# A change to a kernel

A Trainium2 kernel in Tile. Each change is traced through the code before it is run; then its result is given, and at the end why.

## The inputs

From the reference program:

~~~python
D_MODEL = 1024
BATCH = 1
SEQ = 1024
DEPTH = 1
HEAD_DIM = 64
NSA_HEADS = 8
NSA_KV = 2
NSA_REP = NSA_HEADS // NSA_KV
RWKV_HEADS = 8
NSA_WIDTH = NSA_HEADS * HEAD_DIM
RWKV_WIDTH = RWKV_HEADS * HEAD_DIM
MIX_WIDTH = NSA_WIDTH + RWKV_WIDTH
KV_WIDTH = NSA_KV * HEAD_DIM
ROPE_DIM = HEAD_DIM // 4
ROPE_THETA = 500000.0
CMP_BLOCK = 32
CMP_STRIDE = 16
CMP_HIDDEN = 256
SEL_BLOCK = 64
SEL_TOPK = 8
WINDOW = 512
Q_BLOCK = 128
DECAY_RANK = 64
ICLR_RANK = 64
RWKV_SHIFT_WIDTH = 3 * RWKV_WIDTH + DECAY_RANK + ICLR_RANK
IN_SIZES = (NSA_WIDTH, KV_WIDTH, KV_WIDTH, KV_WIDTH, KV_WIDTH, KV_WIDTH, KV_WIDTH,
            3 * NSA_HEADS, NSA_WIDTH, RWKV_SHIFT_WIDTH, RWKV_WIDTH)
IN_WIDTH = sum(IN_SIZES)
SCALE = HEAD_DIM ** -0.5
RMS_EPS = 1e-6
GN_EPS = 64e-5
NEG_INF = -1e30
FORCE_BONUS = 1e3
kernel_name = "hymba_nsa_rwkv7_hybrid"
_drawn_inputs = setup_inputs
def setup_inputs(seed: int = 0) -> dict:
    key = jax.random.key(seed)
    ks = jax.random.split(key, 24)
    f32 = jnp.float32
    def nrm(k, shape, scale):
        return jax.random.normal(k, shape, f32) * scale
    L = DEPTH
    return {
        "x": nrm(ks[0], (BATCH, SEQ, D_MODEL), 1.0),
        "norm_g": 1.0 + nrm(ks[1], (L, D_MODEL), 0.05),
        "w_in": nrm(ks[2], (L, D_MODEL, IN_WIDTH), D_MODEL ** -0.5),
        "cmp_pos_k": nrm(ks[3], (L, CMP_BLOCK, HEAD_DIM), 0.1),
        "cmp_w1_k": nrm(ks[4], (L, CMP_BLOCK * HEAD_DIM, CMP_HIDDEN), (CMP_BLOCK * HEAD_DIM) ** -0.5),
        "cmp_w2_k": nrm(ks[5], (L, CMP_HIDDEN, HEAD_DIM), CMP_HIDDEN ** -0.5),
        "cmp_pos_v": nrm(ks[6], (L, CMP_BLOCK, HEAD_DIM), 0.1),
        "cmp_w1_v": nrm(ks[7], (L, CMP_BLOCK * HEAD_DIM, CMP_HIDDEN), (CMP_BLOCK * HEAD_DIM) ** -0.5),
        "cmp_w2_v": nrm(ks[8], (L, CMP_HIDDEN, HEAD_DIM), CMP_HIDDEN ** -0.5),
        "shift_mu": jax.random.uniform(ks[9], (L, RWKV_SHIFT_WIDTH), f32),
        "decay_w0": jax.random.uniform(ks[10], (L, RWKV_WIDTH), f32, -4.0, 1.0),
        "decay_up": nrm(ks[11], (L, DECAY_RANK, RWKV_WIDTH), 0.1 * DECAY_RANK ** -0.5),
        "iclr_a0": nrm(ks[12], (L, RWKV_WIDTH), 0.5),
        "iclr_up": nrm(ks[13], (L, ICLR_RANK, RWKV_WIDTH), 0.5 * ICLR_RANK ** -0.5),
        "k_k": 0.85 + nrm(ks[14], (L, RWKV_WIDTH), 0.05),
        "k_a": 1.0 + nrm(ks[15], (L, RWKV_WIDTH), 0.05),
        "r_k": nrm(ks[16], (L, RWKV_WIDTH), 0.1),
        "gn_w": 1.0 + nrm(ks[17], (L, RWKV_WIDTH), 0.05),
        "gn_b": nrm(ks[18], (L, RWKV_WIDTH), 0.02),
        "w_out": nrm(ks[19], (L, MIX_WIDTH, D_MODEL), MIX_WIDTH ** -0.5),
        "final_g": 1.0 + nrm(ks[20], (D_MODEL,), 0.05),
    }
def setup_inputs(seed=0):
    import zlib
    import numpy as np
    out = dict(_drawn_inputs(seed))
    spreads = {}
    factors = {'cmp_pos_k': 8.0,
     'cmp_w1_k': 3.713,
     'cmp_w2_k': 3.753,
     'cmp_pos_v': 6.011,
     'decay_up': 8.0,
     'k_k': 6.378,
     'k_a': 2.952,
     'gn_w': 3.099,
     'gn_b': 7.681}
    for name, (base, spread) in spreads.items():
        noise = np.random.default_rng([zlib.crc32(name.encode()), seed]).standard_normal(out[name].shape)
        drawn = base * np.exp(spread * noise) if base else spread * noise
        out[name] = __import__('jax').numpy.asarray(drawn.astype(out[name].dtype))
    for name, factor in factors.items():
        out[name] = (out[name] * factor).astype(out[name].dtype)
    return out
~~~

## The kernel

This version passes the check below. Parts that the changes do not touch are left out, as marked.

~~~python
import math
from contextlib import ExitStack
import numpy as np
import concourse.bass as bass
import concourse.tile as tile
from concourse import mybir
from concourse.masks import make_identity
FT = mybir.dt.float32
FR = mybir.dt.float32r
BF = mybir.dt.bfloat16
I32 = mybir.dt.int32
AF = mybir.ActivationFunctionType
OP = mybir.AluOpType
# ... lines 14 to 16 left out
S = 1024
D = 1024
# ... lines 19 to 23 left out
def shape_constants():
# ... lines 25 to 28 left out
    inv = f32(500000.0) ** (-np.arange(half, dtype=f32) / f32(half))
# ... lines 30 to 63 left out
def trunk_kernel(ctx, tc, x, norm_g, w_in, cmp_pos_k, cmp_w1_k, cmp_w2_k, cmp_pos_v, cmp_w1_v,
# ... lines 65 to 67 left out
    V, A, G, T = nc.vector, nc.scalar, nc.gpsimd, nc.tensor
    def plain(a):
        return a.bitcast(FT) if a.dtype == FR else a
    def dma(o, i):
        return nc.sync.dma_start(plain(o), plain(i))
# ... lines 73 to 75 left out
    def pool(stack, name, side=None, space=None, bufs=1):
        kw = dict(name=name, bufs=bufs, reuse_waits="tile")
# ... lines 78 to 81 left out
        return stack.enter_context(tc.tile_pool(**kw))
    const = ctx.enter_context(tc.tile_pool(name="const", bufs=1, side="left"))
    small = ctx.enter_context(tc.tile_pool(name="small", bufs=2, side="left"))
    dram = ctx.enter_context(tc.tile_pool(name="dram", bufs=1, space=DRAM))
    proj_stack, start_stack, rwkv_stack, elem_stack = (ExitStack() for _ in range(4))
    pj = pool(proj_stack, "pj", "left")
# ... lines 88 to 90 left out
    def st(dt=FT, name="st"):
        return pj.tile([128, 512], dt, tag="st", name=name, bufs=3)
    def mm(o, l, r, start=True, stop=True):
        return T.matmul(o, l, r, start=start, stop=stop)
# ... lines 95 to 155 left out
        V.tensor_scalar(ii, v.bitcast(I32), 1, None, op0=OP.arith_shift_right)
# ... lines 157 to 173 left out
    dQ = dram.tile([512, S], FT, name="dQ")
    dU = dram.tile([128, 3, 512], FR, name="dU")
    dG = dram.tile([2, 40, S], FR, name="dG")
    dQH = dram.tile([512, S], FR, name="dQH")
    dQL = dram.tile([512, S], FR, name="dQL")
    dKH = [dram.tile([128, S], FR, name=f"dKH{b}") for b in range(2)]
    dKL = [dram.tile([128, S], FR, name=f"dKL{b}") for b in range(2)]
    dKC = [dram.tile([128, S], FT, name=f"dKC{b}") for b in range(2)]
    dKF = [dram.tile([128, S], FT, name=f"dKF{b}") for b in range(2)]
# ... lines 183 to 190 left out
    wv = w_in.rearrange("l (k p) c -> p (l k) c", p=128)
    gt = const.tile([128, 8, 24], FT, name="gt")
    def start_stage():
        sp = pool(start_stack, "start", "right")
# ... lines 195 to 201 left out
        wh, wl = [], []
        raws = []
        for q in range(4):
            dma(xts[q + 1], xr[q + 1])
            raw = sp.tile([128, 2, 280], FT, name=f"vr{q}")
# ... lines 207 to 215 left out
        for raw in raws:
# ... lines 217 to 223 left out
        for t in range(8):
            xt = xts[t]
# ... lines 226 to 241 left out
            pv = p.rearrange("p (k t) -> p k t", t=128)
            A.activation(hh[half][:, :, o], pv, AF.Copy)
            V.tensor_tensor(hl[half][:, :, o], pv, hh[half][:, :, o].bitcast(FT), op=OP.subtract)
        for t in range(8):
            half, o = t // 4, slice((t % 4) * 128, (t % 4) * 128 + 128)
            if t == 5:
                prepare_constants(prow)
                G.tensor_copy(pair01, pair)
            p = psJ("pv")
            for k in range(8):
                a, b = hh[half][:, k, o], hl[half][:, k, o]
                mm(p[:, :280], a, wh[k], start=(k == 0), stop=False)
                mm(p[:, :280], b, wh[k], start=False, stop=False)
                mm(p[:, :280], a, wl[k], start=False, stop=(k == 7))
            vs_ = st()
            A.activation(vs_[:, 0:256], p[:, 0:256], AF.Copy)
# ... lines 258 to 260 left out
        V.tensor_scalar(gt, gt, 0.5, 0.5, op0=OP.mult, op1=OP.add)
        up = sp.tile([128, 3, 512], FR, name="up")
        for i in range(2):
            A.activation(up[:, i, :], ups[i], AF.Copy)
            r = slice(i * 64, i * 64 + 64)
            G.tensor_tensor(up[r, 2, :], ups[i][r], up[r, i, :].bitcast(FT), op=OP.subtract)
        dma(dU, up)
        ar_ = sp.tile([40, 2, S], FT, name="augr")
        dma(ar_, aug.rearrange("b p t -> p b t"))
# ... lines 270 to 291 stand in the diff
                for k in range(8):
                    wh, wl = (t[:, k % 4, :] for t in self.w[k // 4])
                    a, b = hh[half][:, k, :], hl[half][:, k, :]
                    mm(p, wh, a, start=(k == 0), stop=False)
                    yield
                    mm(p, wl, a, start=False, stop=False)
                    yield
                    mm(p, wh, b, start=False, stop=(k == 7))
                    if k == 7:
                        self.use(p, half)
# ... lines 302 to 320 stand in the diff
        def through(self, name):
            last = [g.name for g in self.groups].index(name)
            while self.at < last or (self.at == last and self.gen is not None):
                self.step(1)
    def shifted(i, outs):
        last = []
        def use(p, half):
            mt = pj.tile([128, 513], FT, tag="mt", name="mt", bufs=1)
            if half == 0:
                G.memset(mt[:, 0:1], 0.0)
            else:
                G.tensor_copy(mt[:, 0:1], last[0])
            A.activation(mt[:, 1:513], p, AF.Copy, scale=mu(i))
            if half == 0:
                last.append(small.tile([128, 1], FT, tag="last", name="last"))
                G.tensor_copy(last[0], mt[:, 512:513])
            V.scalar_tensor_tensor(outs[half], p, omm(i), mt[:, 0:512], op0=OP.mult, op1=OP.add)
        return use
    wS = pj.tile([128, S], FR, name="wS")
    aS = pj.tile([128, S], FR, name="aS")
    up_f = {}
    state = [None]
    HP = [slice(0, 64), slice(64, 128)]
    OP_ = [slice(64, 128), slice(0, 64)]
    def r2(name, bufs, shape=(128, 512), dt=FT):
        return rw.tile(list(shape), dt, tag=name, name=name, bufs=bufs)
    def e2(name, bufs, shape=(128, 512)):
        return re.tile(list(shape), FT, tag=name, name=name, bufs=bufs)
    def s2t():
        return e2("s2", 5)
    def psb1(tag, bufs=1):
        return lambda name: rps.tile([128, 512], FT, tag=tag, name=name, bufs=bufs)
    psE, psB, psN, psC, psY = psb1("E"), psb1("B", 2), psb1("N"), psb1("C"), psb1("Y")
    def v3(t, n=64):
        return t.rearrange("p (c t) -> p c t", t=n)
    FI = (slice(0, 256), slice(256, 512))
    def wkv_load(n):
        fp, qd = n // 4, n % 4
        ts_ = slice(qd * 256, qd * 256 + 256)
        rkv = [e2("mix" + "rkv"[i], 2) for i in range(3)]
        for i in range(3):
            dma(rkv[i].rearrange("p (f t) -> p f t", f=2),
                dM[i].rearrange("f p t -> p f t")[:, 2 * fp:2 * fp + 2, ts_])
        if qd == 0:
            up_f[fp] = rw.tile([128, 3, 256], FR, tag="up", name="up", bufs=1)
            dma(up_f[fp], dU[:, :, fp * 256:fp * 256 + 256])
        U[n] = dict(rkv=rkv)
    def wkv_elementwise(n):
        fp, qd = n // 4, n % 4
        r, k, v = U[n]["rkv"]
        hs = slice(qd * 256, qd * 256 + 256)
        up = up_f[fp]
        sq = s2t()
        for fi in range(2):
            A.activation(sq[:, FI[fi]], k[:, FI[fi]], AF.Square, scale=kkc(2 * fp + fi))
        p = psE("pss")
        for c in range(4):
# ... lines 378 to 383 stand in the diff
        p = psE("pw")
        for fi in range(2):
            fs = slice(fi * 128, fi * 128 + 128)
            mm(p[:, FI[fi]], up[:, 0, fs], wS[:, hs], stop=False)
            mm(p[:, FI[fi]], up[0:64, 2, fs], wS[0:64, hs], start=False)
        cum = s2t()
        for fi in range(2):
# ... lines 391 to 401 stand in the diff
            mm(p[:, FI[fi]], up[:, 1, fs], aS[:, hs], stop=False)
            mm(p[:, FI[fi]], up[64:128, 2, fs], aS[64:128, hs], start=False)
        th = s2t()
        for fi in range(2):
            A.activation(th[:, FI[fi]], p[:, FI[fi]], AF.Tanh, bias=ha0(2 * fp + fi), scale=0.5)
        yield
        pn = psE("pn")
        for c in range(4):
            T.transpose(pn[:, c * 128:(c + 1) * 128], rn[:, c * 128:(c + 1) * 128], ident)
        kkn = s2t()
        for fi in range(2):
            V.scalar_tensor_tensor(kkn[:, FI[fi]], k[:, FI[fi]], kkc(2 * fp + fi), pn[:, FI[fi]],
# ... lines 414 to 438 stand in the diff
        U[n].update(ar=ar, bk=bk, PC=PC, v=v, dg=dg)
        yield
        p = psE("pbon")
        mm(p, ones2, rk)
        sv = s2t()
        V.tensor_tensor(sv, p, v, op=OP.mult)
        dma(dS[n], sv)
        yield
    def wkv_products(n):
        u = U[n]
        ar, bk, v = u["ar"], u["bk"], u["v"]
        g = [r2(f"g{e}", 3, (128, 8, 2, 64)) for e in range(2)]
        cr = r2("cr", 1, (128, 8, 32))
        dA = dram.tile([2, 2, 8, 32, 32], FT, tag="dA", name="dA", bufs=2)
        dT = dram.tile([2, 2, 8, 32, 32], FT, tag="dT", name="dT", bufs=2)
        for q in range(2):
            p = [psB("pp"), psB("pp")]
            for c in range(4):
                for e in range(2):
                    l = bk[HP[e], q * 4 + c, e:e + 2, :].rearrange("p a t -> p (a t)")
                    mm(p[e][:, c * 128:(c + 1) * 128], l, ar[HP[e], q * 4 + c, :, :])
# ... lines 460 to 465 left out
        V.tensor_tensor(b2, b2, u["PC"].unsqueeze(2).to_broadcast([128, 8, 128]), op=OP.mult)
        b3 = bk[64:128, :, 2, :]
        G.tensor_tensor(b3, b3, u["PC"][64:128].unsqueeze(2).to_broadcast([64, 8, 64]), op=OP.mult)
# ... lines 469 to 479 left out
        tmp = r2("ltmp", 1, (128, 80))
        tt = r2("tt", 2, (128, 8, 64))
        yield
        for e in range(2):
            G.memset(tt[e * 64 + 32:e * 64 + 64, :, 0:32], 0.0)
        for j in range(31):
            m, n = j // 4 + 1, 31 - j
            tv = tmp[:, :m * n].rearrange("p (m n) -> p m n", n=n)
            G.tensor_tensor(tv, la[:, j:j + 1, j + 1:].to_broadcast([128, m, n]),
                            lt[:, :m, j:j + 1].to_broadcast([128, m, n]), op=OP.mult)
            G.tensor_tensor(lt[:, :m, j + 1:], lt[:, :m, j + 1:], tv, op=OP.add)
# ... lines 491 to 497 left out
                    dT[e, b].rearrange("c s t -> s c t"))
        u.update(g=g, tt=tt, cr=cr)
        yield
    def wkv_values(n):
        u = U[n]
# ... lines 503 to 508 stand in the diff
                T.transpose(p[e][:, c * 64:(c + 1) * 64],
                            bk[HP[e], c, e:e + 2, :].rearrange("p a t -> p (a t)"), ident[HP[e], HP[e]])
        for e in range(2):
            A.activation(bt[e].rearrange("p a b -> p (a b)"), p[e], AF.Copy)
        yield
        p = psB("pvt")
        for c in range(8):
            for e in range(2):
                mm(p[OP_[e], c * 64:(c + 1) * 64], v[HP[e], c * 64:(c + 1) * 64], center[HP[e], HP[e]])
        for e in range(2):
            A.activation(x1[e][OP_[e]].rearrange("p a b -> p (a b)"), p[OP_[e]], AF.Copy)
        u.update(x1=x1, bt=bt)
        yield
    def wkv_inverse(n):
        u = U[n]
        tt, cr = u["tt"], u["cr"]
        t11 = r2("t11", 1, (128, 8, 32))
        for e in range(2):
            rows = slice(e * 64, e * 64 + 32)
            V.transpose(t11[rows], tt[rows, :, 0:32])
        yield
        p = psN("px")
        for c in range(8):
            for e in range(2):
                rows, orow = slice(e * 64, e * 64 + 32), slice(e * 64 + 32, e * 64 + 64)
                mm(p[orow, c * 32:(c + 1) * 32], cr[rows, c, :], t11[rows, c, :])
        xs = t11
        for e in range(2):
            orow = slice(e * 64 + 32, e * 64 + 64)
            A.activation(xs[orow].rearrange("p a b -> p (a b)"), p[orow, :256], AF.Copy)
        yield
        p = psN("pt12")
        for c in range(8):
            for e in range(2):
                rows, orow = slice(e * 64, e * 64 + 32), slice(e * 64 + 32, e * 64 + 64)
                mm(p[rows, c * 32:(c + 1) * 32], xs[orow, c, :], tt[orow, c, 32:64])
        for e in range(2):
            rows = slice(e * 64, e * 64 + 32)
            V.tensor_copy(tt[rows, :, 32:64], p[rows, :256].rearrange("p (c t) -> p c t", t=32))
        yield
    def wkv_chain(n):
# ... lines 550 to 558 stand in the diff
            pc = psC("pc")
            pv = pc[:, 0:384].rearrange("p (f w) -> p f w", w=192)
            z = small.tile([128, 2, 64], FT, tag="z", name="z", bufs=1)
            sl = (c, 4 + c)
            for fi, e in pairs:
                mm(pv[HP[e], fi, 0:64], g[e][:, sl[fi], 0, :], x1[e][:, sl[fi], :])
            V.tensor_copy(z, pv[:, :, 0:64])
            for fi, e in pairs:
                o = slice(sl[fi] * 64, sl[fi] * 64 + 64)
                mm(py[HP[e], o], x1[e][HP[e], sl[fi], :], ar[HP[e], sl[fi], 1, :], start=(fi == 0),
                   stop=False)
            yield
            for fi, e in pairs:
                mm(pv[HP[e], fi, 64:128], tt[HP[e], sl[fi], :], z[HP[e], fi, :])
            to, at_ = (x1, c + 1) if c < 3 else (U[n + 1]["x1"], 0) if qd < 3 else (None, 0)
            if to:
                for fi, e in pairs:
                    mm(pv[HP[e], fi, 128:192], dg[HP[e], sl[fi], :], x1[e][HP[e], sl[fi], :],
                       start=(fi == 0), stop=False)
            V.tensor_copy(x1[0][HP[0], c:8:4, :], pv[HP[0], :, 64:128])
            A.activation(x1[1][HP[1], c:8:4, :], pv[HP[1], :, 64:128], AF.Copy)
            yield
            if to:
                for fi, e in pairs:
                    mm(pv[HP[e], fi, 128:192], bt[e][:, sl[fi], :], x1[e][:, sl[fi], :],
                       start=False, stop=(fi == 1))
                V.tensor_copy(to[0][HP[0], at_:8:4, :], pv[HP[0], :, 128:192])
                A.activation(to[1][HP[1], at_:8:4, :], pv[HP[1], :, 128:192], AF.Copy)
            for fi, e in pairs:
                o = slice(sl[fi] * 64, sl[fi] * 64 + 64)
                mm(py[HP[e], o], x1[e][:, sl[fi], :], g[e][:, sl[fi], 1, :], start=False,
                   stop=(fi == 1))
            if c == 3:
                sq, y = r2("nq", 1), r2("ny", 1)
                A.activation(sq, py, AF.Square)
                for fi in range(2):
                    A.activation(y[:, FI[fi]], py[:, FI[fi]], AF.Copy, scale=gnw(2 * fp + fi))
                u.update(sq=sq, y=y)
            yield
    def wkv_norm(n):
        u = U[n]
        fp, qd, sq, y = n // 4, n % 4, u["sq"], u["y"]
        p = psN("pvar")
        for c in range(4):
# ... lines 603 to 608 stand in the diff
        pn = psN("pyn")
        for c in range(4):
            T.transpose(pn[:, c * 128:(c + 1) * 128], rs[:, c * 128:(c + 1) * 128], ident)
        sv = r2("nq", 1)
        dma(sv, dS[n])
        V.tensor_tensor(y, y, pn, op=OP.mult)
        for fi in range(2):
            V.scalar_tensor_tensor(y[:, FI[fi]], y[:, FI[fi]], gnb(2 * fp + fi), sv[:, FI[fi]],
                                   op0=OP.add, op1=OP.add)
        dma(dY.rearrange("f p t -> p f t")[:, 2 * fp:2 * fp + 2, qd * 256:qd * 256 + 256],
            y.rearrange("p (f t) -> p f t", f=2))
        yield
    def silu2(dst):
        def use(p, half):
            o = st(name="silu")
            A.activation(o, p, AF.Tanh, scale=0.5)
            V.scalar_tensor_tensor(o, o, 1.0, p, op0=OP.add, op1=OP.mult)
            dma(dst[:, half * 512:half * 512 + 512], o)
        return use
    def split_out(scale, dfull, dh, dl, rows0):
        def use(p, half):
            hs = slice(half * 512, half * 512 + 512)
            a, ah, al = st(FT, "spa"), st(FR, "sph"), st(FR, "spl")
            A.activation(a, p, AF.Copy, scale=scale)
# ... lines 633 to 641 left out
    def rotate(n, srcs, dhs, dls):
        rows = 16 * n
        ct, sn = c4([128, S], FT, "ropc"), c4([128, S], FT, "rops")
        for i, tb in enumerate((ct, sn)):
            dma(tb[:rows], rope[i:i + 1].to_broadcast([n, 16, S]))
        a, w = c4([128, S], FT, "ropa"), c4([128, S], FT, "ropw")
        per = n // len(srcs)
        for i, sr in enumerate(srcs):
            v = sr.rearrange("(h d) t -> h d t", d=64)
            dma(a[i * per * 16:(i + 1) * per * 16], v[:, 0:16, :])
            for h in range(per):
                o = (i * per + h) * 16
                dma(w[o:o + 8], v[h, 8:16, :])
                dma(w[o + 8:o + 16], v[h, 0:8, :])
        yield
        G.tensor_tensor(a[:rows], a[:rows], ct[:rows], op=OP.mult)
        G.tensor_tensor(w[:rows], w[:rows], sn[:rows], op=OP.mult)
        yield
        G.tensor_tensor(a[:rows], a[:rows], w[:rows], op=OP.add)
        h_, l_ = c4([128, S], FR, "roph"), c4([128, S], FR, "ropl")
        G.tensor_copy(h_[:rows], a[:rows])
        yield
        G.tensor_tensor(l_[:rows], a[:rows], h_[:rows].bitcast(FT), op=OP.subtract)
        for i in range(len(srcs)):
            for d, t in ((dhs[i], h_), (dls[i], l_)):
                dma(d.rearrange("(h d) t -> h d t", d=64)[:, 0:16, :],
                    t[i * per * 16:(i + 1) * per * 16])
        yield
    def compress(b, w1, w2):
        kc = []
        for g in range(2):
            k2 = c4([128, S], FT, "kc2")
            dma(k2[0:64, :], dKC[b][g * 64:g * 64 + 64, :])
            dma(k2[64:128, 0:1023], dKC[b][g * 64:g * 64 + 64, 1:1024])
            kc.append(k2.rearrange("p (b s) -> p s b", s=16))
        w1v = w1.rearrange("l (u p) c -> p (l u) c", p=128)
        w2t = cp.tile([128, 2, 64], FT, tag="w2", name="w2", bufs=1)
        dma(w2t, w2.rearrange("l (n p) d -> p (l n) d", p=128))
        s2 = cp.tile([128, 2, 126], FT, tag="cs2", name="cs2", bufs=1)
        def load(q):
            wt = c4([128, 4, 256], FT, "w1")
            dma(wt, w1v[:, q * 4:q * 4 + 4, :])
            return wt
        def pick(q):
# ... lines 686 to 702 stand in the diff
            wt = ready.pop(0)
            for u in range(4):
                for n in range(2):
                    mm(p[:, n * 126:n * 126 + 126], wt[:, u, n * 128:(n + 1) * 128],
                       xt[:, u].rearrange("p g b -> p (g b)"), start=(q == 0 and u == 0 and n == 0),
# ... lines 708 to 715 stand in the diff
        V.scalar_tensor_tensor(s2, s2, 1.0, p2, op0=OP.add, op1=OP.mult)
        yield
        p = psE("pcm2")
        if b == 0:
            G.memset(kcD, 0.0)
            for n in range(2):
                for e in range(2):
                    mm(p[e * 64:e * 64 + 64, :126], w2t[:, n, :], s2[:, n, :], start=(n == 0),
                       stop=(n == 1))
            for e in range(2):
                es = slice(e * 64, e * 64 + 64)
                A.activation(kcD[es, :, e, 0:63], p[es, :126].rearrange("p (g b) -> p g b", g=2),
                             AF.Copy, scale=0.5)
        else:
            V.memset(vc, 0.0)
            for n in range(2):
                for g in range(2):
                    mm(p[g * 64:g * 64 + 63, :64], s2[:, n, g * 63:g * 63 + 63], w2t[:, n, :],
                       start=(n == 0), stop=(n == 1))
            for g in range(2):
                A.activation(vc[g * 64:g * 64 + 63, :], p[g * 64:g * 64 + 63, :64], AF.Copy, scale=0.5)
        yield
    K1, K2, vt = {}, {}, []
    def load_keys(b):
        for g in range(2):
            gs = slice(g * 64, g * 64 + 64)
            k1 = ka.tile([128, S], FR, name=f"k1{b}{g}")
# ... lines 743 to 745 left out
        for g in range(2):
            gs = slice(g * 64, g * 64 + 64)
            k2 = ka.tile([104, S], FR, name=f"k2{b}{g}")
# ... lines 749 to 755 left out
    def load_queries(i, n):
        L = {"n": n}
# ... lines 758 to 762 left out
        L["q1"] = aq.tile([128, 8, 128], FR, tag="q1", name="q1", bufs=2)
        dma(L["q1"][0:64], hv)
        dma(L["q1"][64:128], lv)
        for b in range(2):
            L["q2", b] = aq.tile([104, 8, 128], FR, tag="q2", name="q2", bufs=3)
            if n == 0:
                G.tensor_copy(L["q2", b][0:64], L["q1"][0:64].bitcast(FT))
            else:
                dma(L["q2", b][0:64], hv)
        return L
    def compressed(i, L):
        p = psM("pcs")
        mm(p, identb, cmb[:, i:i + 1, :].to_broadcast([128, 8, 64]), stop=False)
        for j in range(4):
            mm(p[:, j * 128:(j + 1) * 128], L["qt"][:, j, :],
# ... lines 778 to 781 left out
        V.tensor_reduce(m8, s8, axis=AX.X, op=OP.max)
        pe = h2("pc", 2, (128, 8, 64))
        V.tensor_tensor(pe, s8, m8.unsqueeze(2).to_broadcast([128, 8, 64]), op=OP.subtract)
        A.activation(pe, pe, AF.Exp)
        z8 = sm.tile([128, 8], FT, tag="z8", name="z8")
        V.tensor_reduce(z8, pe, axis=AX.X, op=OP.add)
        V.reciprocal(z8, z8)
        if i == 0:
            V.tensor_scalar(z8, z8, row31, None, op0=OP.mult)
        gv = gt[:, i, :].rearrange("p (h b) -> p h b", b=3)[:, :, 0]
        pw = h2("pc", 2, (128, 4, 2, 64))
        if i >= 4:
            V.tensor_tensor(pe, pe, z8.unsqueeze(2).to_broadcast([128, 8, 64]), op=OP.mult)
            sp = sm.tile([128, 2, 68], FT, tag="sp", name="sp")
            V.memset(sp[:, :, 0:4], 0.0)
            V.tensor_reduce(sp[:, :, 4:68], pe.rearrange("p (g r) c -> p g c r", g=2),
                            axis=AX.X, op=OP.add)
            a4 = sp[:, :, 4:68].rearrange("p g (j k) -> p g j k", k=4)
            b4 = sp[:, :, 0:64].rearrange("p g (j k) -> p g j k", k=4)
            im = sm.tile([128, 2, 16], FT, tag="im", name="im")
            hf_ = sm.tile([128, 2, 16], FT, tag="imh", name="imh")
            V.tensor_reduce(im, a4[:, :, :, 0:3], axis=AX.X, op=OP.add)
            V.tensor_tensor(hf_, a4[:, :, :, 3], b4[:, :, :, 3], op=OP.add)
            V.scalar_tensor_tensor(im, hf_, 0.5, im, op0=OP.mult, op1=OP.add)
            V.tensor_tensor(im, im, impb[:, (i - 4) * 16:(i - 3) * 16].unsqueeze(1)
                            .to_broadcast([128, 2, 16]), op=OP.add)
# ... lines 808 to 819 left out
        V.tensor_tensor(pw.rearrange("p r g c -> p g r c"), pe.rearrange("p (g r) c -> p g r c", g=2),
                        pg.rearrange("p (g r) -> p g r", g=2).unsqueeze(3)
                        .to_broadcast([128, 2, 4, 64]), op=OP.mult)
# ... lines 823 to 838 left out
    def row_max(i, b, L):
        k0 = span(i, b)
# ... lines 841 to 843 left out
        q1 = L["q1"]
# ... lines 845 to 880 left out
        V.tensor_tensor(L["q2", b][64:104], p[64:104, None, :128].to_broadcast([40, 8, 128]),
                        rowsel[64:104, :].unsqueeze(2).to_broadcast([40, 8, 128]), op=OP.mult)
        yield
    def row_max_pieces(i, b):
        k0 = span(i, b)
# ... lines 886 to 890 left out
    class Branch:
# ... lines 892 to 909 left out
        def values(self, kt):
            if kt == 0:
                self.po = psO("po")
            pr = self.pr.pop(kt)
            for g in range(2):
                mm(self.po[g * 64:g * 64 + 64, :], vt[self.b][:, self.k0 + kt, g * 64:g * 64 + 64],
                   pr[:, g * 512:(g + 1) * 512], start=(kt == 0), stop=(kt == self.nk - 1))
            if kt == 0:
                self.acc = pr
            else:
                s = a2("acc", 2, (128, 1024)) if kt == 1 else self.acc
                G.tensor_tensor(s, self.acc, pr, op=OP.add)
                self.acc = s
            if kt == self.nk - 1:
                self.ps = a2("pos", 1)
                A.activation(self.ps, self.po, AF.Copy)
# ... lines 926 to 963 left out
    def load_w_out():
        wn = w_out.rearrange("l (n x) c -> (l n) x c", x=512)
        for k in (4, 5, 6, 7, 0, 1, 2, 3):
            raw = f4([128, D], FT, "wor")
            if k < 4:
                for g in range(2):
                    r0 = g * 256 + k * 64
# ... lines 971 to 991 left out
        G.tensor_tensor(yr, yr, sr, op=OP.mult)
        A.activation(yr, yr, AF.Copy, scale=0.5)
        split_mix(i, 4, yr)
    def output(i, tags=(0, 0)):
        mh, ml = mix[i]
        xt = f4([128, D], FT, "xt")
# ... lines 998 to 1037 left out
    def g_wda():
        ts = [None, None]
        sh = shifted(12, ts)
        def use(p, half):
# ... lines 1042 to 1044 left out
            lo = st(FR)
            A.activation(t[0:64], t[0:64], AF.Tanh)
            for r, o, d in ((HP[0], HP[1], wS), (HP[1], HP[0], aS)):
                A.activation(d[r, hs], t[r], AF.Copy)
                V.tensor_tensor(lo[r], t[r], d[r, hs].bitcast(FT), op=OP.subtract)
                dma(d[o, hs], lo[r])
        return Group("wda", [(C_WD, 128, 0)], use)
    def g_gr(f):
        return Group(f"gr{f}", [(C_GR + f * 128, 128, 0)], silu2(dSR[f]))
    def g_kc(b):
        def use(p, half):
            a = st(name="kca")
            A.activation(a, p, AF.Copy)
            dma(dKC[b][:, half * 512:half * 512 + 512], a)
        return Group(f"kc{b}", [((C_KC, C_VC)[b], 128, 0)], use)
    def g_k(b):
        return Group(("ks", "kw")[b], [((C_KS, C_KW)[b], 128, 0)], split_out(1.0, dKF[b], dKH[b], dKL[b], 0))
    def g_q(r):
        return Group(f"q{r}", [(C_Q + r * 128, 128, 0)], split_out(0.125, dQ, dQH, dQL, r * 128))
    def g_gn(r):
        return Group(f"gn{r}", [(C_GN + r * 64, 64, 0), (C_GN + 256 + r * 64, 64, 64)], silu2(dSG[r]))
    groups = ([g_wda()] + [g_rkv(f, i) for f in range(4) for i in range(3)] + [g_kc(0), g_kc(1)]
              + [g_k(0), g_k(1)] + [g_q(r) for r in range(4)] + [g_gn(r) for r in range(4)]
# ... lines 1068 to 1074 stand in the diff
        with tc.high_priority(offset=100000):
            return next(gen, None)
    def whole(gen):
        with tc.high_priority(offset=100000):
            for _ in gen:
                pass
    def weave(n, sides, quota):
        chain = wkv_chain(n)
        for j in range(12):
            with tc.high_priority(offset=200000):
                next(chain)
            filler.step(quota // 2)
            for gen in sides.get(j, ()):
                piece(gen)
            filler.step(quota - quota // 2)
        whole(chain)
# ... lines 1091 to 1095 left out
    cmp_stack = ExitStack()
    def c4(shape, dt, name):
        return cp.tile(shape, dt, tag="c4", name=name, bufs=6)
    def load_masks():
        for h, (m, src) in enumerate(((maskb.rearrange("p a b -> p (a b)"), 0),
                                      (cmb.rearrange("p a b -> p (a b)"), L_CM))):
            lc = st(name="lc")
            dma(lc, late[:, src:src + 512])
            G.tensor_copy(m, lc)
    def open_keys():
        nonlocal cp
        elem_stack.close()
        cp = pool(cmp_stack, "cp", "right")
    cp = None
    filler.through("v1")
    wkv_load(0)
    wkv_load(1)
# ... lines 1113 to 1184 stand in the diff
    sm = pool(ctx, "sm", "right", bufs=2)
    ps = pool(ctx, "ps2", "right", PSUM)
    def psb(tag, bufs):
        return lambda name: ps.tile([128, 512], FT, tag=tag, name=name, bufs=bufs)
    psT, psS, psM = psb("T", 2), psb("S", 2), psb("M", 2)
    PEQ = {mybir.EngineType.PE}
    nmt = [[ka.tile([128, 104], FT, name=f"nm{b}{j}") for j in range(2)] for b in range(2)]
    for b in range(2):
        for j in range(2):
            G.memset(nmt[b][j][:, 0:96], 0.0)
# ... lines 1195 to 1197 left out
    G.memset(ones64, 1.0)
    keep = ka.tile([128, L_END - L_IMP], FT, name="keep")
    impb, row31, rowsel = keep[:, 0:64], keep[:, 64:65], keep[:, 65:73]
    aq_stack = ExitStack()
    aq = pool(aq_stack, "aq", "right")
    def h2(name, bufs, shape=(128, 512)):
        return aq.tile(list(shape), FT, tag=name, name=name, bufs=bufs)
    TILES = (1, 5, 4, 3, 6, 2, 7, 0)
    with tc.manual_schedule(engines=PEQ):
        L = load_queries(TILES[0], 0)
# ... lines 1208 to 1212 left out
        comp, rm0, rm1 = compressed(TILES[0], L), row_max(TILES[0], 0, L), row_max(TILES[0], 1, L)
        filler.step(36)
        for gen, n in ((comp, 10), (rm0, 5), (rm0, 5), (comp, 5), (rm0, 5), (rm0, 5), (comp, 5),
                       (rm1, 5), (rm1, 5), (rm1, 5), (rm1, 5), (rm0, 8), (rm1, 0)):
            next(gen)
            filler.step(n)
        for gen in (comp, rm0, rm1):
# ... lines 1220 to 1222 left out
    at = pool(ctx, "at", "left")
# ... lines 1224 to 1227 left out
        return pso.tile([128, 512], FT, tag="P", name=name, bufs=1)
    def a2(name, bufs, shape=(128, 512)):
        return at.tile(list(shape), FT, tag=name, name=name, bufs=bufs)
    def f4(shape, dt, name):
        return at.tile(shape, dt, tag="f4", name=name, bufs=2)
    def w4(shape, dt, name):
        return at.tile(shape, dt, tag="w4", name=name, bufs=16)
# ... lines 1235 to 1237 left out
    class Side:
        def __init__(self):
            self.pieces = []
        def add(self, gen, n, start=0.0, stop=1.0):
            for k in range(n):
                self.pieces.append((start + (stop - start) * (k + 0.5) / n, len(self.pieces), gen))
        def at(self, gen, steps, nk):
# ... lines 1245 to 1251 left out
    def run(br, side):
        for kt in range(br.nk):
            br.scores(kt)
            late_values.append((br, kt))
            side.emit((kt + 0.6) / br.nk)
            if len(late_values) > 1:
                u, k = late_values.pop(0)
                u.values(k)
            side.emit((kt + 1) / br.nk)
    before = None
    wout = load_w_out()
    with tc.manual_schedule(engines=PEQ):
        for n, i in enumerate(TILES):
# ... lines 1265 to 1268 left out
            for b in range(2):
                side = Side()
# ... lines 1271 to 1288 left out
            L = L1
# ... lines 1290 to 1302 left out
def kernel(**inputs):
# ... lines 1304 to 1308 left out
    for name in _INS + _CONST:
        a = np.ascontiguousarray(given[name])
        arrays[f"in_{name}_dram"] = a
        args.append(nc.dram_tensor(f"in_{name}_dram", a.shape, mybir.dt.from_np(a.dtype),
                                   kind="ExternalInput").ap())
    for i, (shape, dtype) in enumerate(_OUTS):
        dt = mybir.dt.from_np(np.dtype(dtype))
        args.append(nc.dram_tensor(f"out_{i}_dram", shape, dt, kind="ExternalOutput").ap())
# ... lines 1317 to 1321 left out
~~~

## The check

Each version is built for the chip and then run in the instruction-level simulator with its race detector on. The run must end, and the outputs must be finite and agree with the reference within bounds. A version can fail by a data race, a semaphore race, a deadlock, NaN or inf, wrong values, a read of memory that it has not written, or a refusal by the build. The simulator fills memory that was never written with NaN and refuses most reads of bytes that still belong to an earlier tile. Tile gives a tile its slot at its first write; tiles of one tag take their slots in the order in which the code first writes them, while other ready work may be reordered; a deadlock over slots is found when the kernel is built.

## Change 1, to the kernel above

~~~diff
--- before.py
+++ after.py
@@ -270,22 +270,20 @@
         ag = sp.tile([40, 2, S], FR, name="aug")
         A.activation(ag, ar_, AF.Copy)
         dma(dG.rearrange("b p t -> p b t"), ag)
-    def load_w(pieces, name, q):
-        ks = slice(4 * q, 4 * q + 4)
-        raw = pj.tile([128, 4, 128], FT, tag="wr", name=name + "r", bufs=1)
-        for src, n, dst in pieces:
-            dma(raw[:, :, dst:dst + n], wv[:, ks, src:src + n])
-        wh = pj.tile([128, 4, 128], FR, tag="wh", name=name + "h", bufs=3)
-        wl = pj.tile([128, 4, 128], FR, tag="wl", name=name + "l", bufs=3)
-        A.activation(wh, raw, AF.Copy)
-        V.tensor_tensor(wl, raw, wh.bitcast(FT), op=OP.subtract)
-        return wh, wl
     class Group:
         def __init__(self, name, pieces, use):
             self.name, self.pieces, self.use, self.w = name, pieces, use, []
-        def load(self, n):
-            while len(self.w) < n:
-                self.w.append(load_w(self.pieces, self.name, len(self.w)))
+        def fetch(self, q):
+            ks = slice(4 * q, 4 * q + 4)
+            self.raw = pj.tile([128, 4, 128], FT, tag="wr", name=self.name + "r", bufs=1)
+            for src, n, dst in self.pieces:
+                dma(self.raw[:, :, dst:dst + n], wv[:, ks, src:src + n])
+        def split(self):
+            wh = pj.tile([128, 4, 128], FR, tag="wh", name=self.name + "h", bufs=3)
+            wl = pj.tile([128, 4, 128], FR, tag="wl", name=self.name + "l", bufs=3)
+            A.activation(wh, self.raw, AF.Copy)
+            V.tensor_tensor(wl, self.raw, wh.bitcast(FT), op=OP.subtract)
+            self.w.append((wh, wl))
         def run(self):
             for half in range(2):
                 p = psJ("p_" + self.name)
@@ -302,19 +300,33 @@
                     yield
     class Filler:
         def __init__(self, groups):
-            self.groups, self.at, self.gen = groups, -1, None
+            self.groups, self.at, self.gen, self.i = groups, -1, None, 0
+        def weights(self):
+            if self.at + 1 == len(self.groups):
+                return
+            g = self.groups[self.at + 1]
+            if self.i == 2:
+                g.fetch(0)
+            elif self.i == 22:
+                g.split()
+                g.fetch(1)
+            elif self.i == 40:
+                g.split()
         def step(self, n):
             while n and self.at < len(self.groups):
                 if self.gen is None:
                     self.at += 1
                     if self.at == len(self.groups):
                         return
-                    self.groups[self.at].load(2)
-                    for g in self.groups[self.at + 1:self.at + 2]:
-                        g.load(1)
-                    self.gen = self.groups[self.at].run()
+                    if self.at == 0:
+                        for q in range(2):
+                            self.groups[0].fetch(q)
+                            self.groups[0].split()
+                    self.gen, self.i = self.groups[self.at].run(), 0
                 try:
                     next(self.gen)
+                    self.weights()
+                    self.i += 1
                     n -= 1
                 except StopIteration:
                     self.gen = None
@@ -378,6 +390,7 @@
             mm(p[:, 2 * c:2 * c + 2], sq[:, c * 128:(c + 1) * 128], mi[:, 0:128:64])
         ss = small.tile([128, 8], FT, tag="kss", name="kss")
         V.tensor_scalar(ss, p[:, :8], 1e-24, None, op0=OP.max)
+        yield
         rn = s2t()
         rsqrt(small, ss, 8, "krs", v3(rn))
         yield
@@ -391,11 +404,11 @@
             A.activation(cum[:, FI[fi]], p[:, FI[fi]], AF.Tanh, bias=hw0(2 * fp + fi), scale=0.5)
         V.tensor_scalar(cum, cum, -0.5 * DECAY, -0.5 * DECAY, op0=OP.mult, op1=OP.add)
         V.tensor_tensor_scan(cum, rst, cum, 0.0, op0=OP.mult, op1=OP.add)
+        yield
         P = s2t()
         A.activation(P, cum, AF.Exp)
         iP = s2t()
         A.activation(iP, cum, AF.Exp, scale=-1.0)
-        yield
         p = psE("pa_")
         for fi in range(2):
             fs = slice(fi * 128, fi * 128 + 128)
@@ -414,25 +427,28 @@
                                    op0=OP.mult, op1=OP.mult)
         ar = r2("ar", 3, (128, 8, 2, 64))
         bk = e2("bk", 1, (128, 8, 3, 64))
-        kk3, P3, iP3, th3 = v3(kkn), v3(P), v3(iP), v3(th)
+        kk3, P3, iP3 = v3(kkn), v3(P), v3(iP)
         V.scalar_tensor_tensor(ar[:, :, 0, 1:], kk3[:, :, 1:], -1.0, P3[:, :, :63],
                                op0=OP.mult, op1=OP.mult)
         A.activation(ar[:, :, 0, 0:1], kk3[:, :, 0:1], AF.Copy, scale=-1.0)
+        G.tensor_tensor(ar[:, :, 1, :], v3(r), P3, op=OP.mult)
+        yield
+        th3 = v3(th)
         V.scalar_tensor_tensor(kkn, th, 1.0, kkn, op0=OP.add, op1=OP.mult)
         V.scalar_tensor_tensor(bk[:, :, 0, :], kk3, 0.5, iP3, op0=OP.mult, op1=OP.mult)
         for fi in range(2):
             V.tensor_scalar(th[:, FI[fi]], th[:, FI[fi]], ka2(2 * fp + fi), ka1(2 * fp + fi),
                             op0=OP.mult, op1=OP.add)
         G.tensor_tensor(th, th, k, op=OP.mult)
+        A.activation(bk[64:128, :, 2, :], bk[64:128, :, 0, :], AF.Copy)
+        yield
         V.tensor_tensor(bk[:, :, 1, :], th3, iP3, op=OP.mult)
-        A.activation(bk[64:128, :, 2, :], bk[64:128, :, 0, :], AF.Copy)
-        G.tensor_tensor(ar[:, :, 1, :], v3(r), P3, op=OP.mult)
+        PC = small.tile([128, 8], FT, tag="PC", name="PC", bufs=4)
+        V.tensor_copy(PC, P3[:, :, 63])
         rk = s2t()
         for fi in range(2):
             V.scalar_tensor_tensor(rk[:, FI[fi]], r[:, FI[fi]], rkc(2 * fp + fi), th[:, FI[fi]],
                                    op0=OP.mult, op1=OP.mult)
-        PC = small.tile([128, 8], FT, tag="PC", name="PC", bufs=4)
-        V.tensor_copy(PC, P3[:, :, 63])
         dg = r2("dg", 3, (128, 8, 64))
         G.tensor_tensor(dg, id2.unsqueeze(1).to_broadcast([128, 8, 64]),
                         PC.unsqueeze(2).to_broadcast([128, 8, 64]), op=OP.mult)
@@ -503,6 +519,9 @@
         bk, v = u["bk"], u["v"]
         x1 = [r2(f"x1{e}", 2, (128, 8, 64)) for e in range(2)]
         bt = [r2(f"bt{e}", 2, (128, 8, 64)) for e in range(2)]
+        if n % 4 == 0:
+            for e in range(2):
+                G.memset(x1[e][HP[e], 0:8:4, :], 0.0)
         p = [psB("pbt"), psB("pbt")]
         for c in range(8):
             for e in range(2):
@@ -550,9 +569,6 @@
         u = U[n]
         fp, qd = n // 4, n % 4
         g, x1, bt, tt, ar, dg = (u[k] for k in ("g", "x1", "bt", "tt", "ar", "dg"))
-        if qd == 0:
-            for e in range(2):
-                G.memset(x1[e][HP[e], 0:8:4, :], 0.0)
         py = psY("py")
         pairs = [(fi, e) for fi in range(2) for e in range(2)]
         for c in range(4):
@@ -603,6 +619,7 @@
             mm(p[:, 2 * c:2 * c + 2], sq[:, c * 128:(c + 1) * 128], mi[:, 0:128:64])
         vv = small.tile([128, 8], FT, tag="yss", name="yss")
         V.tensor_scalar(vv, p[:, :8], 1.0 / 64, 64e-5, op0=OP.mult, op1=OP.add)
+        yield
         rs = r2("nq", 1)
         rsqrt(small, vv, 8, "yrs", v3(rs))
         yield
@@ -686,17 +703,13 @@
             xt = cp.tile([128, 4, 2, 63], FT, tag="xc", name="xc", bufs=1)
             uh, o = q // 2, (q % 2) * 8
             pos = cols[:, 41 + 16 * b + 4 * q:45 + 16 * b + 4 * q]
-            for g in range(2):
-                V.tensor_tensor(xt[:, :, g, :], kc[g][:, o:o + 8:2, uh:uh + 63],
-                                pos.unsqueeze(2).to_broadcast([128, 4, 63]), op=OP.add)
+            for g, en in enumerate((V, G)):
+                en.tensor_tensor(xt[:, :, g, :], kc[g][:, o:o + 8:2, uh:uh + 63],
+                                 pos.unsqueeze(2).to_broadcast([128, 4, 63]), op=OP.add)
             return xt
-        yield
-        ready = [load(0)]
-        yield
-        ready.append(load(1))
+        ready = [load(q) for q in range(4)]
         yield
         xt = pick(0)
-        ready.append(load(2))
         yield
         p = psE("pcm")
         for q in range(4):
@@ -708,8 +721,6 @@
                        stop=(q == 3 and u == 3 and n == 1))
             if q < 3:
                 xt = pick(q + 1)
-                if q == 0:
-                    ready.append(load(3))
                 yield
         p2 = p[:, 0:252].rearrange("p (n c) -> p n c", n=2)
         A.activation(s2, p2, AF.Tanh, scale=0.5)
@@ -1068,7 +1079,7 @@
               + [g_gr(r) for r in range(4)])
     groups = {g.name: g for g in groups}
     filler = Filler([groups[n] for n in
-                     ("wda r0 r1 k0 k1 v0 v1 kc0 kc1 r2 k2 r3 k3 v2 v3 ks kw q0 q1 q2 q3 "
+                     ("wda r0 r1 k0 k1 v0 v1 r2 k2 r3 k3 v2 v3 kc0 kc1 ks kw q0 q1 q2 q3 "
                       "gn1 gn0 gn2 gn3 gr0 gr1 gr2 gr3").split()])
     U = {}
     def piece(gen):
@@ -1113,72 +1124,83 @@
     whole(wkv_elementwise(0))
     whole(wkv_products(0))
     whole(wkv_values(0))
-    filler.through("kc0")
+    filler.through("r2")
     whole(wkv_elementwise(1))
-    filler.through("kc1")
+    filler.through("k2")
     prod = wkv_products(1)
     whole(prod)
-    filler.through("r2")
+    filler.through("r3")
     whole(wkv_inverse(0))
-    filler.through("k2")
+    filler.through("k3")
     load_masks()
-    with tc.manual_schedule(engines={mybir.EngineType.PE, mybir.EngineType.Pool}):
+    E = mybir.EngineType
+    with tc.manual_schedule(engines={E.PE, E.Pool, E.DVE, E.Activation}):
         keys = []
+        nxt_elem = wkv_load(2) or wkv_elementwise(2)
+        def call(f):
+            f()
+            yield
         for n in range(8):
             sides = {}
             def side(gen, *steps):
                 for j in steps:
                     sides.setdefault(j, []).append(gen)
+            elem = nxt_elem
+            if n < 7:
+                side(wkv_values(n + 1), 0, 1)
+                inv = wkv_inverse(n + 1)
+            if n < 6:
+                side(elem, *((0, 1, 2, 3, 3, 4, 5, 8) if n == 0 else (0, 1, 2, 3, 4, 5, 8)))
+            if 0 < n < 7:
+                side(prod, 0, 1, 2, 3, 4, 5)
             if n > 0:
-                side(wkv_norm(n - 1), 0, 3)
-            if 0 < n < 7:
-                side(prod, 0, 1, 2, 3, 4, 5, 6)
+                side(wkv_norm(n - 1), 0, 2, 4)
+            if n < 6:
+                prod = wkv_products(n + 2)
+                side(prod, 6, 7, 7, 10, 11)
+            if n < 5:
+                def ahead(n=n):
+                    if n == 1:
+                        filler.through("v3")
+                    wkv_load(n + 3)
+                nxt_elem = wkv_elementwise(n + 3)
+                side(call(ahead), 6)
+                side(nxt_elem, 11)
             if n < 7:
-                side(wkv_values(n + 1), 0, 1, 1)
-                side(wkv_inverse(n + 1), 9, 10, 11)
-            if n < 6:
-                if n == 2:
-                    filler.through("v3")
-                wkv_load(n + 2)
-                elem = wkv_elementwise(n + 2)
-                prod = wkv_products(n + 2)
-                side(elem, 0, 1, 2, 3, 8)
-                side(prod, 6, 7, 7, 11)
+                side(inv, 9, 10, 11)
             if n == 6:
-                filler.through("q3")
-                def first():
-                    open_keys()
-                    keys.append(rotate(4, dKF, dKH, dKL))
-                    next(keys[0])
-                    keys.append(compress(0, cmp_w1_k, cmp_w2_k))
-                    next(keys[1])
-                    yield
+                side(call(open_keys), 1)
+                def comp(b, w1, w2):
+                    keys.append(compress(b, w1, w2))
+                    next(keys[-1])
+                def rot(*a):
+                    keys.append(rotate(*a))
+                    next(keys[-1])
                 def nxt(k):
-                    next(keys[k])
-                    yield
-                def new(g):
-                    keys.append(g)
-                    next(g)
-                    yield
-                side(first(), 1)
-                for k, j in ((0, 4), (0, 5), (1, 5), (0, 6), (1, 6), (1, 7), (1, 8), (1, 9), (1, 10),
-                             (1, 11)):
-                    side(nxt(k), j)
+                    side(call(lambda: next(keys[k])), j)
+                side(call(lambda: comp(0, cmp_w1_k, cmp_w2_k)), 1)
+                for j in (4, 6, 7, 8, 9, 10):
+                    nxt(0)
+                side(call(lambda: comp(1, cmp_w1_v, cmp_w2_v)), 9)
+                j = 11
+                nxt(1)
             if n == 7:
-                side(nxt(1), 0)
-                side(new(rotate(8, [dQ], [dQH], [dQL])), 0)
-                side(new(compress(1, cmp_w1_v, cmp_w2_v)), 1)
-                for k, j in ((3, 2), (2, 3), (3, 3), (2, 4), (3, 4), (2, 5), (3, 5), (3, 6), (3, 7),
-                             (3, 8), (3, 9)):
-                    side(nxt(k), j)
+                for j in (0, 1, 2, 3, 4):
+                    nxt(1)
+                side(call(lambda: rot(4, dKF, dKH, dKL)), 1)
+                for j in (5, 6, 7):
+                    nxt(2)
+                side(call(lambda: (filler.through("q3"), rot(8, [dQ], [dQH], [dQL]))), 4)
+                for j in (8, 9, 10):
+                    nxt(3)
             weave(n, sides, (7, 7, 7, 8, 8, 8, 7, 7)[n])
         for g in keys:
             assert next(g, None) is None
         norm = wkv_norm(7)
         next(norm)
-        filler.step(6)
         next(norm)
-        whole(norm)
+        filler.step(12)
+        next(norm)
     cmp_stack.close()
     rwkv_stack.close()
     ka = pool(ctx, "ka", "right")
~~~

### Trace

1. The hunks, in order.
- `load_w` becomes `Group.fetch` and `Group.split` (tags wr 1, wh 3, wl 3).
- `Filler` spreads the next group's weights over steps i = 2, 22, 40.
- `wkv_elementwise` gains and moves yields; the writes of `ar`, `bk`, `PC` move (tags s2 5, bk 1, psum E 1).
- The `x1` memset moves from `wkv_chain` to `wkv_values`.
- `wkv_norm` gains a yield.
- `compress` loads all four w1 pieces first (tag c4); `pick` splits its adds over V and G.
- kc0 and kc1 move after v3 in the filler order.
- The manual schedule now covers PE, Pool, DVE and Activation. All side steps are redealt, and at n = 6 and 7 the order of compress and rotate changes.

2. Filler: is a wh slot free at i = 40? A group has 2·8·3 = 48 yields. The current group holds q0 and q1, and the next q0 takes the third slot at i = 22. The current q0 is last read in half 1, k = 3, third matmul, which is i = 24 + 11 = 35. The split at 40 therefore waits on an earlier matmul. For wr (1 slot), `fetch(1)` follows `split()` of q0. Group 0 does fetch, split, fetch, split. The last group returns at `self.at + 1 == len(self.groups)`. Weights exist before every read.

3. Order of groups: does `wkv_load(4)` find its dM rows? `ahead` at n = 1 calls `filler.through("v3")` first. After v3, n = 1 gives at least 4 + 35 steps, n = 2 gives 84 and n = 3, 4, 5 give 96 each: 411 in all. kc0 through q3 need 8·48 = 384. So kc0 and kc1 are emitted before compress reads dKC, and q3 before rotate(8) reads dQ.

4. Elementwise now has eight pieces. n = 0 deals 0,1,2,3,3,4,5,8. Later units get one piece at 11 of the turn before and seven at 0,1,2,3,4,5,8. The counts match.
Tag s2 in order: sq, rn, cum, P, iP, th, kkn, rk, sv. th takes sq's slot, kkn takes cum's, rk takes rn's (read by the transposes before), and sv takes kkn's. Each release comes earlier in program order.
psum E: each of pss, pw, pa_, pn is read out within its own piece.

5. Tag mix (2): load(n+3) at step 6 replaces unit n+1, whose v is last read by `wkv_values(n + 1)` at step 1. bk (1): first written at step 4, while `wkv_values(n + 1)` reads the old one at step 0. Products still get five pieces before values, 5 + 6 = 11 in all, as 4 + 7 was before. These hold.

6. `x1` memset: does it touch live bytes? values(4) runs at n = 3, where `to` is None for the last chunk, so chain 3 does not write unit 4's x1. The memset covers HP[e], columns 0:8:4; the copies cover OP_[e]. It precedes chain 4's reads. Norm has three pieces at 0, 2, 4, and nq is rewritten by the chain only at c == 3.

7. cr (1 slot): inverse(n+1) reads it at step 10, while products(n+2) runs from step 6. With DVE and Activation now in program order, an early write of cr would matter. The lines that write cr are left out, so nothing is concluded.

8. compress has seven pieces. Unit 0: step 1, then 4,6,7,8,9,10 at n = 6. Unit 1: step 9, then 11, then n = 7 steps 0 to 4. c4 has 6 slots: two kc2 and four w1 fill it exactly. Unit 1's loads at 9 are registered after unit 0's piece at 9, which does q = 3, so all six slots are released by then. w2 (1) is reloaded by a DMA waiting for unit 0's matmul at 10; SP is not in the manual set, so other DMAs can pass. `pick` on G uses SBUF operands only.

9. c4 at n = 7. keys[2] is rotate(4): piece 1 at step 1, pieces 2 to 4 at 5, 6, 7. keys[3] is rotate(8): piece 1 at step 4, pieces 2 to 4 at 8, 9, 10. Compress 1 ends at step 4, releasing its six slots. Is six enough for two rotates overlapped like this?
First writes in code order: rotate(4) ct, sn, a, w (step 1); rotate(8) ct, sn, a, w (step 4); rotate(4) roph (step 6); rotate(4) ropl (step 7).
- After step 4: rotate(4) holds 4, and rotate(8) ct, sn take the other 2. Its a and w wait.
- Step 5: `G.tensor_tensor(a[:rows], a[:rows], ct[:rows]...)` and the sn product release ct and sn of rotate(4). Rotate(8)'s a and w come first in tag order and take both.
- Step 6: the add reads w of rotate(4) for the last time, and roph takes that slot. Held: a, roph of rotate(4) and ct, sn, a, w of rotate(8), which is 6.
- Step 7: `G.tensor_tensor(l_[:rows], a[:rows], h_[:rows].bitcast(FT), op=OP.subtract)` is ropl's first write and needs a seventh slot. It reads a and roph itself, so neither can be free.

10. Who could release one? The earliest candidates are ct and sn of rotate(8), last read by the G products of its piece 2, at step 8. Those stand on Pool after the step 7 subtract, and Pool is in `manual_schedule(engines={E.PE, E.Pool, E.DVE, E.Activation})`, so they may not pass it. The subtract waits for the products and the products wait behind the subtract. Could ropl be placed before rotate(8)'s a or w? No: tiles of one tag are first written in code order. Before the change, rotate(4) finished its four pieces at n = 6 before rotate(8) began at n = 7, so two rotates were never open together.

11. Weighing: filler, elementwise, values, norm and compress close on printed lines. The cr question stays open, and would end in the same kind of failure. The c4 cycle is certain on every schedule that keeps Pool in program order, and it is met while slots are assigned, before any value is computed. The forecast is a deadlock over c4 slots, found at build.

Verdict before the run: it deadlocks (chance of passing: 8 in 100).

### Result

The version deadlocked.

~~~text
DeadlockException: Deadlock detected!
Tile ropl_6362 (needed by I-6388, InstTensorTensor from kernel.py::681) is waiting for a slot of tag 'c4' of pool 'cp' (bufs=6); all of that tag's slots are held by ropa_6166, ropa_6300, ropc_6296, roph_6361, rops_6297, ropw_6301.
Tile sp_8055 (needed by I-8056, InstMemset from kernel.py::807) is waiting for a slot of tag 'sp' (without tag= or offset=, a tile's tag is its name) of pool 'sm' (bufs=2); all of that tag's slots are held by sp_6940, sp_7236.
Tile gr3r_6752 (needed by I-6753, InstDMACopy from kernel.py::72) is waiting for a slot of tag 'wr' of pool 'pj' (bufs=1); all of that tag's slots are held by gr3r_6690.
Tile gr3h_6748 (needed by I-6750, InstActivation from kernel.py::284) is waiting for a slot of tag 'wh' of pool 'pj' (bufs=3); all of that tag's slots are held by gr1h_6507, gr2h_6628, gr2h_6663.
If the tiles on a line above must be live at the same time, raise bufs= for their tag or give some of them another tag.
  line 1339, in kernel: with tile.TileContext(nc, schedule_with_timeline_sim=True) as tc:
~~~

## Trying a fix

Steps 9 and 10 found it: `ropl_6362` waits while `ropa_6166` and `roph_6361` belong to rotate(4), and `ropc_6296`, `rops_6297`, `ropa_6300`, `ropw_6301` to rotate(8). Rotate(8) must open after rotate(4)'s subtract; `bufs=7` would need space that the printed lines do not establish.

~~~diff
--- before.py
+++ after.py
@@ -1191,5 +1191,5 @@
                 for j in (5, 6, 7):
                     nxt(2)
-                side(call(lambda: (filler.through("q3"), rot(8, [dQ], [dQH], [dQL]))), 4)
+                side(call(lambda: (filler.through("q3"), rot(8, [dQ], [dQH], [dQL]))), 7)
                 for j in (8, 9, 10):
                     nxt(3)
~~~

At step 7 `nxt(2)` is registered first, so ropl precedes rotate(8)'s tiles. Rotate(4) then holds at most a, roph and ropl; rotate(8)'s ct, sn and a fit, and its w takes a's slot after the subtract. Pieces at 8, 9, 10 keep their order, and no space is added. The wr, wh and sp waits look like consequences; cr is absent from the message although its writes come earlier. A later fault hidden by this stop is the main risk. Chance of passing: 85 in 100.

The patched version passed the check.

The patched version was not run on a chip; in the check the slot cycle is gone, and no second fault appeared. The patch cures the fault with one moved step. It gives up the overlap of `rotate(8)`'s loads with the middle pieces of `rotate(4)`; the rest of the change stays. The try's "must open after" is too strict. By the same count, rotate(4)'s last piece dealt after rotate(8)'s products would also break the cycle in six slots, because those products release `ropc` and `rops` ahead of the subtract; that order was not run. Whether `bufs=7` fits was not tested.

## Why change 1 failed

The rule is that tiles of one tag take slots in the code order of their first writes, so a waiting tile needs a release that its engine's program order does not put behind it. The slot order is Tile's as stated with the check; the program order comes from `tc.manual_schedule`. Before the change the two rotates lay in different turns, n = 6 and n = 7.

On a chip. The build stops while the instructions are being ordered, so no program exists and nothing reaches a chip.

The trace in hindsight. The forecast was right: steps 9 and 10 decided it. One detail of step 9 is false: "Compress 1 ends at step 4, releasing its six slots". Its last `c4` read is in its sixth piece, the q = 3 matmuls at step 3; the piece at step 4 reads no `c4` tile. Step 1's "All side steps are redealt" is too wide: `wkv_inverse` keeps steps 9, 10 and 11. The finding is unaffected.

Step 7 left `cr` open, and its "would end in the same kind of failure" (step 11) was a guess. The patched version moves no `cr` piece and passed, so that doubt did not come true in this schedule. The weight slots of step 2 ran in the same pass, though not tested alone.

To carry over. When generators that share one slot tag are redealt so that two overlap on a queue kept in program order, list the tag's first writes in code order. Check that each waiting tile's slot is freed by an instruction, on any queue, that does not itself wait for that tile's first write, by program order or through its data.
